# A change to a kernel

A Trainium2 kernel in raw Bass. Each change is traced through the code before it is run; then its result is given, and at the end why.

## The inputs

From the reference program:

~~~python
D_MODEL = 1024
BATCH = 1
SEQ = 512
DEPTH = 2
DEC_BATCH = 1
DEC_SEQ = 32
PAST_LEN = 1024
CHUNK = 64
POOL_WINDOWS = (2, 4, 8, 16)
POOL_GROUPS = len(POOL_WINDOWS)
POOL_WIDTH = D_MODEL // 2
POOL_GD = POOL_WIDTH // POOL_GROUPS
POOL_BUF = max(POOL_WINDOWS) - 1
RET_HEADS = 4
RET_DK = D_MODEL // 8
RET_DV = D_MODEL // 8
RET_WIDTH = RET_HEADS * RET_DV
N_BRANCH = 2
IN_WIDTH = POOL_WIDTH + 4 * RET_WIDTH + N_BRANCH * D_MODEL
D_FF = ((8 * D_MODEL // 3 + 127) // 128) * 128
N_MOD = 9
ROPE_BASE = 10000.0
EPS = 1e-6
kernel_name = "hybrid_pool_retention_streaming_step"
F32 = jnp.float32
_drawn_inputs = setup_inputs
def setup_inputs(seed: int = 0) -> dict:
    key = jax.random.key(seed)
    ks = jax.random.split(key, 24)
    D = D_MODEL
    def nrm(k, shape, s):
        return jax.random.normal(k, shape, jnp.float32) * s
    return {
        "x_prompt": nrm(ks[0], (BATCH, SEQ, D), 1.0),
        "x_sample": nrm(ks[1], (DEC_BATCH, DEC_SEQ, D), 1.0),
        "c_prompt": nrm(ks[2], (BATCH, D), 1.0),
        "c_sample": nrm(ks[3], (DEC_BATCH, D), 1.0),
        "cache_pool": nrm(ks[4], (DEPTH, DEC_BATCH, POOL_BUF, POOL_WIDTH), 1.0),
        "state_ret": nrm(ks[5], (DEPTH, DEC_BATCH, RET_HEADS, RET_DK, RET_DV), 0.3),
        "w_ada": nrm(ks[6], (DEPTH, D, N_MOD * D), 0.5 * D ** -0.5),
        "b_ada": nrm(ks[7], (DEPTH, N_MOD * D), 0.01),
        "norm_g": 1.0 + nrm(ks[8], (DEPTH, 3, D), 0.1),
        "w_up1": nrm(ks[9], (DEPTH, D, 2 * D_FF), D ** -0.5),
        "w_down1": nrm(ks[10], (DEPTH, D_FF, D), D_FF ** -0.5),
        "w_up2": nrm(ks[11], (DEPTH, D, 2 * D_FF), D ** -0.5),
        "w_down2": nrm(ks[12], (DEPTH, D_FF, D), D_FF ** -0.5),
        "w_in": nrm(ks[13], (DEPTH, D, IN_WIDTH), D ** -0.5),
        "pool_map": nrm(ks[14], (DEPTH, POOL_GROUPS, POOL_GD, POOL_GD), POOL_GD ** -0.5),
        "pool_scale": 1.0 + nrm(ks[15], (DEPTH, POOL_WIDTH), 0.1),
        "w_pool_out": nrm(ks[16], (DEPTH, POOL_WIDTH, D), POOL_WIDTH ** -0.5),
        "ret_gn": 1.0 + nrm(ks[17], (DEPTH, RET_WIDTH), 0.1),
        "w_ret_out": nrm(ks[18], (DEPTH, RET_WIDTH, D), RET_WIDTH ** -0.5),
        "w_o": nrm(ks[19], (DEPTH, D, D), D ** -0.5),
        "final_g": 1.0 + nrm(ks[20], (D,), 0.1),
    }
def setup_inputs(seed=0):
    import zlib
    import numpy as np
    out = dict(_drawn_inputs(seed))
    spreads = {}
    factors = {'ret_gn': 3.525}
    for name, (base, spread) in spreads.items():
        noise = np.random.default_rng([zlib.crc32(name.encode()), seed]).standard_normal(out[name].shape)
        drawn = base * np.exp(spread * noise) if base else spread * noise
        out[name] = __import__('jax').numpy.asarray(drawn.astype(out[name].dtype))
    for name, factor in factors.items():
        out[name] = (out[name] * factor).astype(out[name].dtype)
    return out
~~~

## The kernel

This version passes the check below. Parts that the changes do not touch are left out, as marked.

~~~python
from contextlib import ExitStack
import numpy as np
import concourse.bass as bass
from concourse import mybir
ALU = mybir.AluOpType
ACT = mybir.ActivationFunctionType
F32 = mybir.dt.float32
F32R = mybir.dt.float32r
P = 128
D = 1024
TP, TS = 512, 32
T = TP + TS
HT = T // 2
KD = D // P
DEPTH = 2
FF = 2816
HK = FF // P // 2
HEADS, DK = 4, 128
GROUPS, HALO = 4, 15
# ... lines 20 to 26 left out
CHUNKS = 6
# ... lines 28 to 32 left out
R_B, R_N, R_PS, R_GN, R_FG, R_ALL = 0, 72, 96, 100, 104, 112
R_CACHE = HALO * GROUPS
K_ID, K_ONE, K_EPS, K_COS, K_SIN = 0, 128, 256, 258, 258 + T
# ... lines 36 to 38 left out
K_ZETAS = K_ZETA + HEADS * JB
K_GBLK = K_ZETAS + HEADS
K_INV = K_GBLK + HEADS
# ... lines 42 to 47 stand in the diff
       ("head", 2), ("w", 1), ("norm", 1), ("split", 2), ("win", 3), ("g", 0), ("mean", 2), ("map", 0),
       ("var", 2), ("w", 0), ("head", 3), ("w", 1), ("gate", 0), ("norm", 2), ("split", 3), ("g", 1), ("ret", 0),
       ("mean", 3), ("w", 0), ("map", 1), ("var", 3), ("w", 1), ("norm", 3), ("gate", 1), ("ret", 1))
SLOTS = {}
for step_ in MID:
# ... lines 53 to 63 stand in the diff
    def __init__(self, start=0):
        self.n = start
# ... lines 66 to 71 left out
def trunk_kernel(nc, x_prompt, x_sample, c_prompt, c_sample, cache_pool, state_ret, w_ada, b_ada,
# ... lines 73 to 76 left out
    with ctx:
        def sb(name, shape, dt=F32, stack=ctx):
            return stack.enter_context(nc.sbuf_tensor(name, [P, *shape], dt))
        def sem(name):
            return ctx.enter_context(nc.semaphore(name))
# ... lines 82 to 88 left out
        vec_t = sb("vec_t", [DEPTH * R_ALL])
        cache_t = sb("cache_t", [DEPTH * R_CACHE])
        c_silu = sb("c_silu", [2 * KD])
        c_by = sb("c_by", [KD, 2])
# ... lines 93 to 100 left out
        with ExitStack() as st:
            rows_in = sb("rows_in", [DEPTH, 2, P], stack=st)
# ... lines 103 to 108 stand in the diff
            ada_acc = [sb(f"ada_acc{n}", [2, 512], stack=st) for n in range(2)]
        with ExitStack() as st:
            q = sb("q", [HEADS, T], stack=st)
            with ExitStack() as st2:
                k = sb("k", [HEADS, T], stack=st2)
                v = sb("v", [TOK, HEADS * DK], stack=st2)
                yp_hi, yp_lo = sb("yp_hi", [GROUPS, T], F32R, st2), sb("yp_lo", [GROUPS, T], F32R, st2)
                with ExitStack() as st3:
                    masked = sb("masked", [2, TP], stack=st3)
                    kz = sb("kz", [TOK, DK], stack=st3)
                    pf = sb("pf", [2, PW], stack=st3)
                    win = [sb(f"win{n}", [PW], stack=st3) for n in range(2)]
                    first = sb("first", [16], stack=st3)
                    gn_hi, gn_lo = sb("gn_hi", [T], F32R, st3), sb("gn_lo", [T], F32R, st3)
                    masked_s = sb("masked_s", [TS], stack=st3)
                    q_xi = sb("q_xi", [TS], stack=st3)
                    pool_rows = sb("pool_rows", [2, 512], stack=st3)
                m_hi, m_lo = sb("m_hi", [KD // 2, T], F32R, st2), sb("m_lo", [KD // 2, T], F32R, st2)
            ry_hi, ry_lo = sb("ry_hi", [HEADS, T], F32R, st), sb("ry_lo", [HEADS, T], F32R, st)
        acc = ctx.enter_context(nc.psum_tensor("acc", [P, 4, 512], F32))
        ps_mod = ctx.enter_context(nc.psum_tensor("ps_mod", [P, 512], F32))
        ps_misc = ctx.enter_context(nc.psum_tensor("ps_misc", [P, 512], F32))
        ps_sum = ctx.enter_context(nc.psum_tensor("ps_sum", [P, 2, 512], F32))
        ident = const[:, K_ID:K_ID + P]
# ... lines 133 to 136 left out
        rows_landed = sem("rows_landed")
        x_landed = sem("x_landed")
        raw_landed = [sem(f"raw_landed{p}") for p in range(2)]
# ... lines 140 to 146 stand in the diff
        c_ready = sem("c_ready")
        ones_ok = sem("ones_ok")
# ... lines 149 to 151 left out
        rows_copied = sem("rows_copied")
        c_ok = sem("c_ok")
        row_copied = sem("row_copied")
# ... lines 155 to 191 left out
            return prod[:, n % 2, :, :].rearrange("p a t -> p (a t)")
        def map_tile(g):
# ... lines 194 to 199 stand in the diff
            for r0, r1, t in ((R_B, R_N, b_ada[layer:layer + 1, :].rearrange("a (k f) -> (a k) f", f=P)),
                              (R_N, R_PS, norm_g[layer, :, :].rearrange("a (k f) -> (a k) f", f=P)),
                              (R_PS, R_GN, pool_scale[layer:layer + 1, :].rearrange("a (k f) -> (a k) f", f=P)),
                              (R_GN, R_FG, ret_gn[layer:layer + 1, :].rearrange("a (k f) -> (a k) f", f=P)),
                              (R_FG, R_ALL, final_g.rearrange("(k f) -> k f", f=P))):
                eng.dma_start(rows_in[r0:r1, layer, 0, :], t).then_inc(landed, 16)
            eng.dma_start(rows_in[0:R_CACHE, layer, 1, :],
                          cache_pool[layer, 0].rearrange("t (g f) -> (t g) f", f=P)).then_inc(landed, 16)
        block = ctx.enter_context(nc.Block())
        def tallies(count):
            return [Tally() for _ in range(count)]
        @block.sync
# ... lines 212 to 220 stand in the diff
                for dst, src in (first_part, second_part):
                    sp.dma_start(dst, src).then_inc(raw_landed[p], 16)
# ... lines 223 to 236 left out
            def ffn(layer, w_up, w_down, begun=0):
                for half in range(2):
                    for n in range(HK):
                        if half or n >= begun:
                            up((half + n) % 2, w_up, layer, half * HK + n)
# ... lines 242 to 255 stand in the diff
                sp.dma_start(s_old[:, :, :], state_ret.rearrange("l a h p n -> p l (a h) n")[:, layer])\
                    .then_inc(s_landed, 16)
                for kind, n in MID:
                    slot = SLOTS.get((kind, n))
# ... lines 260 to 286 left out
            for layer in range(DEPTH):
                layer_loads(layer)
            for t in range(TOK):
                sp.wait_ge(out_copied, t + 1)
                if t < JB:
                    sp.dma_start(y_prompt[0, t * P:(t + 1) * P, :], y_out[:, t % 2, :]).then_inc(out_done[t % 2], 16)
                else:
                    sp.dma_start(y_sample[0], y_out[0:TS, t % 2, :]).then_inc(out_done[t % 2], 16)
            sp.wait_ge(out_done[0], 16 * 3)
            sp.wait_ge(out_done[1], 16 * 2)
        @block.gpsimd
        def _(pool):
# ... lines 299 to 311 left out
            def turn(first=False, last=False):
                for n in range(KD if first else KD - 1):
                    square_part(n)
                if not first:
# ... lines 316 to 318 left out
                if not first:
# ... lines 320 to 337 left out
            def bring(layer, stage):
                for l, c in moved(layer, stage):
                    for kp in range(4):
                        slot = ada.n % RING
                        pool.wait_ge(ada_used, ada.at(1 - RING))
                        pool.dma_start(ada_raw[slot][:, :, :], ada_source(l, c, kp)).then_inc(ada_landed[slot], 16)
# ... lines 344 to 354 left out
        def _(pe):
# ... lines 356 to 358 left out
            mm = pe.matmul
# ... lines 360 to 367 left out
            def product(out, ws, xs, nk, ready=None):
                for kk in range(nk):
                    if ready is not None and kk in (0, nk - 1):
                        pe.wait_ge(u_ready, ready + (2 * kk if kk else 2 * nk - 4))
                    for n, (a, b) in enumerate(((0, 0), (0, 1), (1, 0))):
                        last = mm(out, ws(a, kk), xs(b, kk), start=(kk == 0 and n == 0),
# ... lines 374 to 381 left out
            def unit_half(p, hf, bank, follow=False, second=False):
                w = w_view(p, "p (b k n) -> p b k n", SLOT, b=2, k=KD)
                take(bank)
                if follow:
                    for kk in range(KD):
# ... lines 387 to 390 left out
                        for b in range(2):
                            for n, (c, d) in enumerate(((0, 0), (0, 1), (1, 0))):
                                last = mm(acc[:, 2 * bank + b, 0:HT], w[c][:, b, kk, :],
# ... lines 394 to 403 left out
            def block_unit(p, place=None):
                begin_unit()
                w = w_view(p, "p (b k n) -> p b k n", SLOT, b=2, k=KD)
                for hf in range(2):
# ... lines 408 to 412 left out
                    if place is not None:
                        mods(place[0], place[1] + hf)
            def mods(todo, place):
                n, behind = divmod(place - LATE - 3, 4)
                if behind or not 0 <= n < len(todo):
                    return
                ada.step(4)
                pe.wait_ge(ada_used, ada.at())
                c = todo[n][1]
                for g in range(2):
                    for b in range(4):
                        last = mm(mod_cols(c // CHUNKS, (c % CHUNKS) * 4 + b, 1)[:, 0, g:g + 1],
# ... lines 425 to 443 stand in the diff
                                     ident[0:2, 0:2], is_transpose=True, start=True, stop=True)
                last.then_inc(rows_turned, 1)
                ada.step(DIRECT)
            def column_sum(kk, *hfs):
                pe.wait_ge(sq_split, squares.at(1))
                squares.step()
                for hf in hfs:
                    for b, part in enumerate((h_hi, h_lo)):
                        last = mm(ps_sum[:, hf, 0:HT], ones[:, :], part[:, kk, cols(hf)],
                                  start=(kk == 0 and b == 0), stop=(kk == KD - 1 and b == 1))
# ... lines 454 to 459 stand in the diff
                take(p)
                for b in range(JB):
                    pe.matmul(acc[:, 2 * p, b * P:(b + 1) * P], x_in[:, b, kk * P:(kk + 1) * P], ident,
# ... lines 463 to 492 stand in the diff
                    u_first = u_t.at(1)
                    u_t.step(2 * HK)
                    for n in range(KD):
                        begin_unit()
                        w = w_view((half + 1 + n) % 2, "p (k n) -> p k n", HK * P, k=HK)
                        take(n % 2)
                        for hf in range(2):
                            last = product(acc[:, 2 * (n % 2) + hf, 0:HT], lambda a, kk: w[a][:, kk, :],
                                           parts(u_hi, u_lo, hf), HK,
# ... lines 502 to 508 left out
                        mods(todo, place + n)
            def head(hd):
# ... lines 511 to 513 left out
                for b in range(JB):
                    pe.matmul(acc[:, 0, b * P:(b + 1) * P], k[:, hd, b * P:(b + 1) * P], ident,
                              is_transpose=True, start=True, stop=True)
                done(0, pe.matmul(acc[0:TS, 1, 0:P], k[:, hd, TP:T], ident, is_transpose=True, start=True, stop=True))
                bank = (ps_mod, ps_misc)
# ... lines 519 to 521 left out
                def values(b):
                    mask_t.step()
                    pe.wait_ge(masked_ok, mask_t.at())
                    pe.matmul(ps_sum[:, 0, b * P:TP], v[:, b, own], masked[:, b % 2, 0:TP - b * P],
# ... lines 526 to 540 left out
                pe.matmul(ps_sum[0:TS, 1, 0:TS], k[:, hd, TP:T], q[:, hd, TP:T], start=True, stop=True)\
# ... lines 542 to 545 left out
                pe.matmul(ps_sum[:, 1, 64:64 + TS], v[0:TS, JB, own], masked_s[0:TS, :], start=True, stop=False)
                pe.matmul(ps_sum[:, 1, 64:64 + TS], s_old[:, hd, :], q_xi[:, :], start=False, stop=True)\
# ... lines 548 to 563 left out
            def middle():
# ... lines 565 to 608 left out
                for mh in range(2):
# ... lines 610 to 623 left out
                    def outs(i):
                        for e in range(2):
                            begin_unit()
                            w = w_view(e, "p (k n) -> p k n", 4 * 256, k=4)
                            for b in range(2):
# ... lines 629 to 640 left out
                                for kk in range(4):
                                    if kk == 3:
                                        pe.wait_ge(side_ready, side_t.at())
                                    for hf in range(2):
                                        for n, (c, d) in enumerate(((0, 0), (0, 1), (1, 0))):
                                            last = mm(acc[:, 2 * b + hf, 0:HT], w[c][:, kk, b * P:(b + 1) * P],
                                                      (m_hi, m_lo)[d][:, kk, cols(hf)],
                                                      start=(kk == 0 and n == 0), stop=(kk == 3 and n == 2))
                                done(b, last)
# ... lines 650 to 660 stand in the diff
                ffn(moved(layer, 2))
            column_sum(KD - 1, 1)
            for t in range(TOK):
# ... lines 664 to 671 left out
                for kk in range(KD):
                    last = pe.matmul(acc[0:rows, 2 * p + kk // 4, (kk % 4) * P:(kk % 4 + 1) * P],
                                     x[:, kk, t * P:t * P + rows], ident, is_transpose=True, start=True, stop=True)
                done(p, last)
        @block.scalar
        def _(act):
# ... lines 678 to 685 left out
            act.dma_start(const[:, 0:K_COS], consts[:, 0:K_COS]).then_inc(ident_in, 16)
            act.dma_start(x_in[:, 0:JB, :], x_prompt[0].rearrange("(b p) f -> p b f", p=P)).then_inc(x_landed, 16)
# ... lines 688 to 697 stand in the diff
                act.activation(w_hi[p][:, :], raw[p][:, :], ACT.Copy).then_inc(w_rounded, 1)
                lands[p].step()
# ... lines 700 to 709 left out
            def norm_root(hf):
                norms.step()
                act.wait_ge(sums_ready, norms.at())
                act.activation(rstd[:, hf * HT:(hf + 1) * HT], ps_sum[:, hf, 0:HT], ACT.Sqrt, scale=1.0 / D, bias=eps)\
                    .then_inc(root_ok, 1)
            def round_h(s, q):
                kk, half = q % KD, q // KD
                to = scaled_x(q)
                scale_t.step()
                act.wait_ge(scaled, scale_t.at())
                for a, b, g in own_spans(half):
                    last = act.activation(h_hi[:, kk, a:b], to[:, a - half * HT:b - half * HT], ACT.Identity,
                                          bias=coef[:, s, 0, kk, g:g + 1], scale=1.0)
                if kk % 2:
                    for a, b, g in own_spans(half):
                        part = to[:, a - half * HT:b - half * HT]
                        last = act.activation(part, part, ACT.Identity, bias=coef[:, s, 0, kk, g:g + 1], scale=1.0)
                last.then_inc(h_rounded, 1)
# ... lines 728 to 730 left out
            def turn(s, first=False):
                if not first:
                    last_square(0)
# ... lines 734 to 751 stand in the diff
                pairs[kk % 2].step()
                square(kk, (acc_free[kk % 2], pairs[kk % 2].at(1)))
# ... lines 754 to 765 stand in the diff
                    square(n, (acc_free[p], pairs[p].at(1)))
            def ffn(s, last_stage):
                def swish(p):
                    wait_group(p)
                    act.activation(acted[:, p, 0, :], acc[:, 2 * p, 0:HT], ACT.Silu).then_inc(acted_ok, 1)
                for half in range(2):
                    for n in range(HK):
                        if half == 0 and n == 0:
                            for q in range(KD, 2 * KD):
                                round_h(s, q)
# ... lines 776 to 779 left out
                            split(0)
# ... lines 781 to 784 left out
                        if n:
                            split((half + n + 1) % 2)
                        for hf in range(2):
                            swish(hf)
                    split(half)
                    for n in range(KD - half):
# ... lines 791 to 793 left out
                        if not (half == 1 and last_stage and n >= KD - 2):
                            split((half + 1 + n) % 2)
            def middle():
                def head(hd):
                    wait_group(0)
                    for b in range(JB):
                        act.activation(kz[:, b, :], acc[:, 0, b * P:(b + 1) * P], ACT.Copy,
                                       scale=const[:, K_ZETA + hd * JB + b:K_ZETA + hd * JB + b + 1])
                    act.activation(kz[0:TS, JB, :], acc[0:TS, 1, 0:P], ACT.Copy,
# ... lines 803 to 805 left out
                    act.activation(q[:, hd, 0:TP], ps_sum[:, 0, :], ACT.Copy)
                    act.activation(q[:, hd, TP:T], ps_sum[:, 1, 64:64 + TS], ACT.Copy).then_inc(y_copied, 1)
# ... lines 808 to 813 left out
                for kind, n in MID:
                    if kind == "w":
                        split(n)
                    if kind in ("split", "mean"):
                        gn_t.step()
                    if kind == "qk":
                        if n >= 2:
                            act.wait_ge(gn_split, gn_t.at())
                        for hf in range(2):
                            wait_group(hf)
                            z = tmp[:, hf, :].rearrange("p (a t) -> p a t", a=2)
                            act.activation(z[64:128], acc[0:64, 2 * hf:2 * hf + 2, 0:HT], ACT.Copy)
                            act.activation(z[0:64], acc[64:128, 2 * hf:2 * hf + 2, 0:HT], ACT.Copy)\
                                .then_inc(swapped, 1)
                    elif kind == "v":
                        for t in range(TOK):
                            p, rows = (n * TOK + t) % 2, (P if t < JB else TS)
                            wait_group(p)
                            act.activation(v[0:rows, t, n * 256:(n + 1) * 256], acc[0:rows, 2 * p, 0:256], ACT.Copy)\
                                .then_inc(acc_free[p], 1)
                    elif kind == "pool":
# ... lines 835 to 846 left out
                        for s in range(2):
                            last = act.activation(pool_rows[0:HALO, s, n * 256:(n + 1) * 256],
                                                  ps_misc[0:HALO, s * 256:(s + 1) * 256], ACT.Copy)
# ... lines 850 to 855 left out
                    elif kind == "map":
                        for e in range(2):
                            wait_group(e)
                            act.activation(halves(map_tile(2 * n + e)), pair_banks(e), ACT.Copy,
                                           scale=vec_t[:, bass.ds(layer_of[0] * R_ALL + (R_PS + 2 * n + e), 1)])\
# ... lines 861 to 871 left out
                    elif kind == "g":
                        for hf in range(2):
# ... lines 874 to 877 left out
                            act.activation(acted[:, hf, :, :], pair_banks(hf), ACT.Silu).then_inc(acc_free[hf], 1)
                gated_t.step(2)
                act.wait_ge(gated, gated_t.at())
                for mh in range(2):
                    def gate_out(i):
# ... lines 883 to 886 left out
                        split(0)
                        for hf in range(2):
                            wait_group(hf)
                        split(1)
# ... lines 891 to 894 left out
                    def outs(i):
                        for e in range(2):
# ... lines 897 to 901 left out
                            split(e)
# ... lines 903 to 906 left out
            for layer in range(DEPTH):
# ... lines 908 to 912 left out
                if layer == 0:
                    act.wait_ge(const_in, 16)
# ... lines 915 to 920 stand in the diff
                act.wait_ge(tails_out, layer * 32 + 64)
            last_square(0)
# ... lines 923 to 925 left out
            for t in range(TOK):
# ... lines 927 to 930 left out
                act.activation(y_out[0:rows, p, :].rearrange("p (b n) -> p b n", b=2), acc[0:rows, 2 * p:2 * p + 2, :],
                               ACT.Copy).then_inc(out_copied, 1)
            act.wait_ge(tails_out, 32 * DEPTH + 32)
            for p in range(2):
                act.wait_ge(s_out[p], 64 * DEPTH + 32)
        @block.vector
        def _(dve):
            unit, ada, pair0, pair1, norms, h_t, odd_t, rounded_t, u_t, swap_t, tails, mask_t, sc_t, y_t, \
                gn_t, sq_t, sums_t, gated_t, steps, chunk = tallies(20)
# ... lines 940 to 955 left out
            def split(p):
                dve.wait_ge(w_rounded, unit.at(1))
                dve.tensor_tensor(w_lo[p][:, :], raw[p][:, :], f(w_hi[p][:, :]), ALU.subtract).then_inc(w_split, 1)
                unit.step()
            def ada_rows(todo, place):
                n, kp = divmod(place, 4)
                if n >= len(todo):
                    return
                slot, to = ada.n % RING, ada_acc[n % 2]
                dve.wait_ge(ada_landed[slot], 16 * (ada.n // RING + 1 - (DIRECT - slot + RING - 1) // RING))
                if kp == 0 and chunk.n >= 2:
                    dve.wait_ge(mods_summed, chunk.at(-1))
                if kp:
                    dve.wait_ge(ada_used, ada.n)
                for e in range(2):
                    for g in range(2):
                        by = c_by[:, 2 * kp + e, g:g + 1]
                        if kp == 0 and e == 0:
                            step(dve.tensor_scalar(to[:, g, :], ada_raw[slot][:, e, :], by, None, ALU.mult))
# ... lines 975 to 977 left out
                        last = dve.scalar_tensor_tensor(to[:, g, :], ada_raw[slot][:, e, :], by, to[:, g, :],
                                                        ALU.mult, ALU.add)
                        if e and g:
                            last.then_inc(ada_used, 1)
                        else:
                            step(last)
                ada.step()
                if kp == 3:
# ... lines 986 to 993 stand in the diff
                    step(dve.tensor_tensor(mod_s[:, j:j + n, g], mod_cols(s, j, n)[:, :, g],
                                           vec_t[:, layer * R_ALL + R_B + 24 * s + j:layer * R_ALL + R_B + 24 * s + j + n],
                                           ALU.add))
                settled()
            def shift_scale(s, layer):
                bias_of(s, layer, 0, 2 * KD)
                o = layer * R_ALL + R_N + KD * s
                step(dve.tensor_copy(coef[:, s, 0, :, :], mod_s[:, 0:KD, :]))
                for g in range(2):
                    step(dve.scalar_tensor_tensor(coef[:, s, 1, :, g], mod_s[:, KD:2 * KD, g], 1.0,
                                                  vec_t[:, o:o + KD], ALU.add, ALU.mult))
                settled()
            def gate_of(s, layer):
                bias_of(s, layer, 2 * KD, KD)
# ... lines 1008 to 1018 stand in the diff
                step(dve.reciprocal(rstd[:, cols(hf)], rstd[:, cols(hf)]))
                settled()
            def make_h(s, half, after=None):
                def scale(q):
                    for a, b, g in own_spans(half):
                        last = dve.scalar_tensor_tensor(scaled_x(q)[:, a - half * HT:b - half * HT], x[:, q % KD, a:b],
                                                        coef[:, s, 1, q % KD, g:g + 1], rstd[:, a:b],
                                                        ALU.mult, ALU.mult)
                    last.then_inc(scaled, 1)
                q0 = half * KD
                if half:
                    dve.wait_ge(h_ready[0], h_t.at())
                scale(q0)
                for q in range(q0, q0 + KD, 2):
                    if q >= 4:
                        dve.wait_ge(h_ready[1], odd_t.at(q // 2 - 1))
                    scale(q + 1)
                    if q + 2 < q0 + KD:
                        if q >= 2:
                            dve.wait_ge(h_ready[0], h_t.at())
                        scale(q + 2)
                    h_t.step()
                    rounded_t.step()
                    dve.wait_ge(h_rounded, rounded_t.at())
                    rounded_t.step()
                    kk = q % KD
                    for a, b, g in own_spans(half):
                        last = dve.scalar_tensor_tensor(h_lo[:, kk, a:b], scaled_x(q)[:, a - half * HT:b - half * HT],
                                                        coef[:, s, 0, kk, g:g + 1], f(h_hi[:, kk, a:b]),
                                                        ALU.add, ALU.subtract)
                    last.then_inc(h_ready[0], 1)
                    if after is not None:
                        after(q)
                if half:
                    odd_t.step(KD)
                    dve.wait_ge(h_ready[1], odd_t.at())
            def half_x(hf, s):
                dve.wait_ge(acc_ready[1], pair1.at(1))
                pair1.step()
                for h, a, b, c, g in PARTS:
                    if h == hf:
                        last = dve.scalar_tensor_tensor(x[:, KD - 1, c:c + b - a], acc[:, 2 + hf, a:b],
                                                        coef[:, s, 2, KD - 1, g:g + 1], x[:, KD - 1, c:c + b - a],
                                                        ALU.mult, ALU.add)
                last.then_inc(acc_free[1], 1)
            def split_second():
                dve.wait_ge(w_rounded, unit.at(1))
                n = SLOT // 2
                dve.tensor_tensor(w_lo[1][:, 0:n], raw[1][:, 0:n], f(w_hi[1][:, 0:n]), ALU.subtract)\
                    .then_inc(second_begun, 1)
                dve.tensor_tensor(w_lo[1][:, n:SLOT], raw[1][:, n:SLOT], f(w_hi[1][:, n:SLOT]), ALU.subtract)\
# ... lines 1070 to 1089 stand in the diff
                dve.wait_ge(acc_ready[p], pairs[p].at(1))
                pairs[p].step()
                for hf, a, b, c, g in PARTS:
                    last = dve.scalar_tensor_tensor(x[:, n, c:c + b - a], acc[:, 2 * p + hf, a:b],
                                                    coef[:, s, 2, n, g:g + 1], x[:, n, c:c + b - a],
                                                    ALU.mult, ALU.add)
# ... lines 1096 to 1110 stand in the diff
                    u_t.step()
                    dve.wait_ge(acted_ok, u_t.at())
# ... lines 1113 to 1116 left out
                    two_parts(u_hi[:, n, cols(hf)], u_lo[:, n, cols(hf)], prod[:, p, 0, :], u_ready)
                def early(q):
# ... lines 1119 to 1136 stand in the diff
                        if n:
                            split((half + n + 1) % 2)
                        for hf in range(2):
                            evict(n, hf, hf)
                            due(todo, place + 2 * n + hf)
                    place += 2 * HK
                    split(half)
                    for n in range(KD - half):
                        update_x(n, n % 2, s)
                        if not (half == 1 and last_stage and n >= KD - 2):
                            split((half + 1 + n) % 2)
                        due(todo, place + n)
                due(todo, place + KD - 1)
                while sets_due:
                    coefficients()
            def due(todo, place):
                if sets_due and place % 4 == 3:
                    coefficients()
                ada_rows(todo, place)
            def window_means(g, b):
# ... lines 1157 to 1160 left out
                step(dve.tensor_tensor(first[:, :], src[:, HALO:HALO + 16],
# ... lines 1162 to 1166 left out
                step(dve.tensor_tensor(other[:, 0:16], first[:, :], pf[:, b, HALO:HALO + 16], ALU.subtract))
                settled()
                two_parts(yp_hi[:, g, :], yp_lo[:, g, :], other[:, 0:T], yp_ready)
            def head(hd, layer):
                for b in range(JB):
# ... lines 1172 to 1174 left out
                    dve.tensor_tensor(masked[:, b % 2, 0:n], const[:, K_MASK + hd * TP:K_MASK + hd * TP + n],
                                      (ps_mod, ps_misc)[b % 2][:, 0:n], ALU.mult).then_inc(masked_ok, 1)
                sc_t.step()
                dve.wait_ge(sc_ready, sc_t.at())
                dve.tensor_tensor(masked_s[0:TS, :], const[0:TS, K_MASK + hd * TP:K_MASK + hd * TP + TS],
                                  ps_sum[0:TS, 1, 0:TS], ALU.mult).then_inc(masked_ok, 1)
# ... lines 1181 to 1189 left out
            def middle(layer):
                for kind, n in MID:
                    if kind == "w":
                        split(n)
# ... lines 1194 to 1232 left out
                    elif kind == "split":
# ... lines 1234 to 1255 left out
                    elif kind == "gate":
                        settled()
                        for hf in range(2):
                            freed(hf)
                            for b in range(2):
                                hd = 2 * n + b
                                last = dve.scalar_tensor_tensor(q[:, hd, cols(hf)], q[:, hd, cols(hf)],
                                                                vec_t[:, bass.ds(layer * R_ALL + (R_GN + hd), 1)],
# ... lines 1264 to 1270 left out
                for mh in range(2):
                    def gate_out(i):
                        for p in range(2):
                            pairs[p].step()
                        split(0)
# ... lines 1276 to 1284 left out
                        split(1)
                    for i in range(4):
                        gate_out(i)
                    def outs(i):
                        for e in range(2):
# ... lines 1290 to 1294 left out
                            split(e)
                    for i in range(2):
                        outs(i)
            for layer in range(DEPTH):
# ... lines 1299 to 1305 stand in the diff
                turn(2, 1)
                ffn(2, moved(layer, 2), layer == DEPTH - 1)
                tails.step()
            half_x(0, 2)
            reciprocal_root(0)
            half_x(1, 2)
            for half in range(2):
                if half:
                    reciprocal_root(1)
                for kk in range(KD):
                    dve.scalar_tensor_tensor(x[:, kk, cols(half)], x[:, kk, cols(half)], vec_t[:, R_FG + kk:R_FG + kk + 1],
# ... lines 1317 to 1320 left out
_OUTS = [((1, TP, D), "float32"), ((1, TS, D), "float32"), ((DEPTH, 1, HALO, 512), "float32"),
         ((DEPTH, 1, HEADS, DK, DK), "float32"), ((DEPTH, 1, HALO, 512), "float32"),
         ((DEPTH, 1, HEADS, DK, DK), "float32")]
# ... lines 1324 to 1346 left out
def kernel(**inputs):
# ... lines 1348 to 1351 left out
    for name in _INS:
        a = np.ascontiguousarray(inputs[name])
        arrays[f"in_{name}"] = a
        args.append(nc.dram_tensor(f"in_{name}", a.shape, mybir.dt.from_np(a.dtype), kind="ExternalInput").ap())
    arrays["in_consts"] = constants()
    args.append(nc.dram_tensor("in_consts", (P, K_ALL), F32, kind="ExternalInput").ap())
    for i, (shape, dtype) in enumerate(_OUTS):
        args.append(nc.dram_tensor(f"out_{i}", shape, mybir.dt.from_np(np.dtype(dtype)), kind="ExternalOutput").ap())
    trunk_kernel(nc, *args)
    r = run_bass_kernel_spmd(nc, [arrays], core_ids=[0])
    return tuple(r.results[0][f"out_{i}"] for i in range(len(_OUTS)))
~~~

## The check

Each version is built for the chip and then run in the instruction-level simulator with its race detector on. The run must end, and the outputs must be finite and agree with the reference within bounds. A version can fail by a data race, a semaphore race, a deadlock, NaN or inf, wrong values, a read of memory that it has not written, or a refusal by the build. The simulator fills memory that was never written with NaN and refuses most reads of bytes that still belong to an earlier tile. The race detector takes semaphore waits and drains, with what follows from them, as order. Queue order serves between TensorE's matmuls and transposes, except in the row-tile case below; on another engine it does not order a compute instruction's write after an earlier compute instruction's read, whatever the distance. It also counts as data races, when nothing orders them, two engines on one PSUM bank and 32-partition quadrant, reads included; two matmuls from different row tiles of one tiling mode into one bank and quadrant; and two Pool instructions in which different Q7 cores both read or both write the same 16 partitions, the cores being counted from each operand's start partition. A wait on an engine's compute instruction covers its earlier compute instructions. Most reads of SBUF or PSUM bytes last written under another tensor's name are refused, padding included.

## Change 1, to the kernel above

~~~diff
--- before.py
+++ after.py
@@ -42,6 +42,7 @@
 K_ALL = K_INV + GROUPS * 16
 RING = 3
 DIRECT = 16
+FIRST_RING = 5
 MID = (("pool", 0), ("w", 0), ("qk", 0), ("w", 1), ("win", 0), ("win", 1), ("v", 0), ("w", 0), ("qk", 1),
        ("head", 0), ("w", 1), ("split", 0), ("pool", 1), ("mean", 0), ("w", 0), ("qk", 2), ("var", 0), ("head", 1),
        ("w", 1), ("norm", 0), ("split", 1), ("win", 2), ("v", 1), ("mean", 1), ("w", 0), ("qk", 3), ("var", 1),
@@ -53,11 +54,8 @@
     if step_[0] in ("qk", "v", "pool", "map", "g"):
         SLOTS[step_] = len(SLOTS) % 2
 def moved(layer, stage):
-    first = {(0, 0): (0, 4), (0, 2): (1, 0), (1, 0): (1, CHUNKS)}.get((layer, stage))
-    if first is None:
-        return ()
-    last = CHUNKS if stage else 3 * CHUNKS
-    return tuple((first[0], c) for c in range(first[1], last))
+    first, last = ((4, 16), (16, 24), (24, 36), (36, 36))[2 * layer + stage // 2]
+    return tuple(divmod(c, 3 * CHUNKS) for c in range(first, last))
 PLACES = 4 * HK + 2 * KD
 LATE = 3
 class Tally:
@@ -103,6 +101,8 @@
             x_in = sb("x_in", [TOK, D], stack=st)
             y_out = sb("y_out", [2, D], stack=st)
             mod_row = sb("mod_row", [4, 512], stack=st)
+            c_rows = sb("c_rows", [P], stack=st)
+            more_raw = [sb(f"more_raw{n}", [2, 512], stack=st) for n in range(FIRST_RING - RING)]
         with ExitStack() as st:
             u_hi, u_lo = sb("u_hi", [HK, T], F32R, st), sb("u_lo", [HK, T], F32R, st)
             ada_raw = [sb(f"ada_raw{n}", [2, 512], stack=st) for n in range(RING)]
@@ -140,7 +140,9 @@
         w_rounded = sem("w_rounded")
         w_split = sem("w_split")
         second_begun = sem("second_begun")
-        ada_first = [sem(f"ada_first{n}") for n in range(RING)]
+        ada_first = [sem(f"ada_first{n}") for n in range(FIRST_RING)]
+        c_landed = sem("c_landed")
+        c_turned = sem("c_turned")
         ada_landed = [sem(f"ada_landed{n}") for n in range(RING)]
         ada_used = sem("ada_used")
         mods_summed = sem("mods_summed")
@@ -194,6 +196,9 @@
             return prod[:, g % 2, :, :].rearrange("p a t -> p (a t)")
         def mod_cols(s, j=0, n=24):
             return ps_mod[:, 48 * s + 2 * j:48 * s + 2 * (j + n)].rearrange("p (j g) -> p j g", g=2)
+        first_raw = ada_raw + more_raw
+        def first_bank(c):
+            return (ps_misc[:, :], ps_sum[:, 0, :], ps_misc[:, :], ps_mod[:, :])[c]
         def ada_source(layer, c, kp):
             return w_ada.rearrange("l (k p) n -> p l k n", p=P)[:, layer, 2 * kp:2 * kp + 2, c * 512:(c + 1) * 512]
         def load_vectors(eng, layer, landed):
@@ -212,9 +217,7 @@
         def _(sp):
             unit, = tallies(1)
             for n, t in enumerate((c_prompt, c_sample)):
-                sp.dma_start(rows_in[R_CACHE + n * KD:R_CACHE + (n + 1) * KD, 0, 1, :],
-                             t.rearrange("a (k f) -> (a k) f", f=P)).then_inc(rows_landed, 16)
-            load_vectors(sp, 0, rows_landed)
+                sp.dma_start(c_rows[n * KD:(n + 1) * KD, :], t.rearrange("a (k f) -> (a k) f", f=P)).then_inc(c_landed, 16)
             def load(p, first_part, second_part):
                 if unit.n >= 2:
                     sp.wait_ge(w_split, unit.at(-1))
@@ -242,14 +245,17 @@
                     for n in range(KD):
                         rows((half + 1 + n) % 2, w_down, layer, half * HK, HK, n * P, P)
             def direct(n):
-                if n >= RING:
-                    sp.wait_ge(ada_used, n - RING + 1)
-                sp.dma_start(ada_raw[n % RING][:, :, :], ada_source(0, n // 4, n % 4)).then_inc(ada_first[n % RING], 16)
+                if n >= FIRST_RING:
+                    sp.wait_ge(ada_used, n - FIRST_RING + 1)
+                sp.dma_start(first_raw[n % FIRST_RING][:, :, :], ada_source(0, n // 4, n % 4))\
+                    .then_inc(ada_first[n % FIRST_RING], 16)
             def layer_loads(layer):
                 if layer == 0:
                     for n in range(DIRECT):
                         direct(n)
-                        if n == RING - 1:
+                        if n == FIRST_RING - 1:
+                            load_vectors(sp, 0, rows_landed)
+                        if n == 12:
                             for j in range(2):
                                 up(j, w_up1, 0, j)
                 ffn(layer, w_up1, w_down1, 0 if layer else 2)
@@ -425,19 +431,19 @@
                                   ada_acc[n % 2][:, g, b * P:(b + 1) * P], const[:, K_ONE:K_ONE + 1],
                                   start=True, stop=True)
                 last.then_inc(mods_summed, 1)
-            def direct_rows():
-                pe.wait_ge(c_ready, 1)
-                for c in range(DIRECT // 4):
-                    if c >= 2:
-                        pe.wait_ge(row_copied, c - 1)
-                    for kp in range(4):
-                        n = 4 * c + kp
-                        pe.wait_ge(ada_first[n % RING], 16 * (n // RING + 1))
-                        for e in range(2):
-                            last = mm((ps_misc, ps_mod)[c % 2][0:2, :], c_by[:, 2 * kp + e, :],
-                                      ada_raw[n % RING][:, e, :], start=(kp == 0 and e == 0),
-                                      stop=(kp == 3 and e == 1))
-                        last.then_inc(ada_used, 1)
+            def direct_rows(c):
+                if c == 0:
+                    pe.wait_ge(c_ready, 1)
+                if c == 2:
+                    pe.wait_ge(row_copied, 1)
+                for kp in range(4):
+                    n = 4 * c + kp
+                    pe.wait_ge(ada_first[n % FIRST_RING], 16 * (n // FIRST_RING + 1))
+                    for e in range(2):
+                        last = mm(first_bank(c)[0:2, :], c_by[:, 2 * kp + e, :], first_raw[n % FIRST_RING][:, e, :],
+                                  start=(kp == 0 and e == 0), stop=(kp == 3 and e == 1))
+                    last.then_inc(ada_used, 1)
+            def turn_rows():
                 pe.wait_ge(row_copied, DIRECT // 4)
                 for j in range(DIRECT):
                     last = pe.matmul(mod_cols(0, j, 1)[:, 0, :], mod_row[0:2, j // 4, (j % 4) * P:(j % 4 + 1) * P],
@@ -454,6 +460,10 @@
                     if kk == KD - 1:
                         last.then_inc(sums_ready, 1)
             pe.wait_ge(ident_in, 16)
+            pe.wait_ge(c_landed, 16 * 2)
+            pe.matmul(ps_mod[:, 0:2 * KD], c_rows[0:2 * KD, :], ident[0:2 * KD, 0:2 * KD], is_transpose=True,
+                      start=True, stop=True).then_inc(c_turned, 1)
+            direct_rows(0)
             pe.wait_ge(x_landed, 16 * 2)
             for kk in range(KD):
                 p = kk % 2
@@ -463,30 +473,28 @@
                               is_transpose=True, start=True, stop=True)
                 done(p, pe.matmul(acc[:, 2 * p + 1, 0:TS], x_in[0:TS, JB, kk * P:(kk + 1) * P], ident[0:TS, 0:TS],
                                   is_transpose=True, start=True, stop=True))
-            pe.wait_ge(rows_landed, 16 * (2 + 6 * DEPTH))
+            pe.wait_ge(rows_landed, 16 * 6 * DEPTH)
             for layer in range(DEPTH):
-                pe.matmul(ps_misc[:, layer * 192:layer * 192 + R_ALL], rows_in[0:R_ALL, layer, 0, :],
+                pe.matmul(ps_sum[:, 1, layer * 192:layer * 192 + R_ALL], rows_in[0:R_ALL, layer, 0, :],
                           ident[0:R_ALL, 0:R_ALL], is_transpose=True, start=True, stop=True)
-                n = R_CACHE + (2 * KD if layer == 0 else 0)
-                last = pe.matmul(ps_misc[:, layer * 192 + R_ALL:layer * 192 + R_ALL + n], rows_in[0:n, layer, 1, :],
+                n = R_CACHE
+                last = pe.matmul(ps_sum[:, 1, layer * 192 + R_ALL:layer * 192 + R_ALL + n], rows_in[0:n, layer, 1, :],
                                  ident[0:n, 0:n], is_transpose=True, start=True, stop=True)
             last.then_inc(rows_t, 1)
+            direct_rows(1)
+            direct_rows(2)
             def ffn(todo):
                 for half in range(2):
-                    place = half * (2 * HK + KD)
+                    place = half * (2 * HK + KD) - 4
                     for n in range(HK):
                         if half == 0 and n == 0:
                             begin_unit()
                             unit_half(0, 0, 0, follow=True)
-                            mods(todo, place)
                             pe.wait_ge(second_begun, seconds.at(1))
                             seconds.step()
                             unit_half(1, 0, 1, second=True)
-                            mods(todo, place + 1)
                             unit_half(0, 1, 0, follow=True)
-                            mods(todo, place + 2)
                             unit_half(1, 1, 1)
-                            mods(todo, place + 3)
                         elif half or n > 1:
                             block_unit((half + n) % 2, (todo, place + 2 * n))
                     place += 2 * HK
@@ -650,11 +658,14 @@
                     for i in range(2):
                         outs(i)
             pe.wait_ge(ones_ok, 1)
+            pe.wait_ge(rows_copied, 2 * DEPTH)
+            pe.wait_ge(row_copied, 2)
             for kk in range(KD):
                 column_sum(kk, 0, 1)
             for layer in range(DEPTH):
                 if layer == 0:
-                    direct_rows()
+                    direct_rows(3)
+                    turn_rows()
                 ffn(moved(layer, 0))
                 layers_begun[0] = 1
                 middle()
@@ -688,10 +699,10 @@
             act.dma_start(x_in[0:TS, JB, :], x_sample[0]).then_inc(x_landed, 16)
             load_vectors(act, 1, rows_landed)
             layer_of = [0]
-            def copy_rows():
-                for c in range(DIRECT // 4):
-                    act.wait_ge(ada_used, 4 * (c + 1))
-                    act.activation(mod_row[0:2, c, :], (ps_misc, ps_mod)[c % 2][0:2, :], ACT.Copy).then_inc(row_copied, 1)
+            def copy_row(c):
+                act.wait_ge(ada_used, 4 * (c + 1))
+                act.activation(mod_row[0:2, c, :], first_bank(c)[0:2, :], ACT.Copy).then_inc(row_copied, 1)
+            def rest_of_const():
                 act.dma_start(const[:, K_COS:K_ALL], consts[:, K_COS:K_ALL]).then_inc(const_in, 16)
             def split(p):
                 act.wait_ge(raw_landed[p], lands[p].at(1) * 32)
@@ -734,18 +745,18 @@
                 norm_root(0)
                 if first:
                     norm_root(1)
-                    copy_rows()
+                    split(0)
+                    split(1)
+                    copy_row(3)
+                    rest_of_const()
                 for q in (0, 1):
                     round_h(s, q)
-                if first:
-                    split(0)
-                else:
+                if not first:
                     last_square(1)
-                for q in (2, 3, 4, 5):
+                for q in (2, 3, 4, 5, 6, 7):
                     round_h(s, q)
-                split(1)
-                for q in (6, 7):
-                    round_h(s, q)
+                    if q == 5 and s != 1 and not first:
+                        split(1)
                 if not first:
                     norm_root(1)
             for kk in range(KD):
@@ -754,12 +765,12 @@
             act.wait_ge(rows_t, 1)
             for layer in range(DEPTH):
                 o = layer * 192
-                act.activation(vec_t[:, layer * R_ALL:(layer + 1) * R_ALL], ps_misc[:, o:o + R_ALL], ACT.Copy)\
+                act.activation(vec_t[:, layer * R_ALL:(layer + 1) * R_ALL], ps_sum[:, 1, o:o + R_ALL], ACT.Copy)\
                     .then_inc(rows_copied, 1)
                 act.activation(cache_t[:, layer * R_CACHE:(layer + 1) * R_CACHE],
-                               ps_misc[:, o + R_ALL:o + R_ALL + R_CACHE], ACT.Copy).then_inc(rows_copied, 1)
-            act.activation(c_silu[:, :], ps_misc[:, R_ALL + R_CACHE:R_ALL + R_CACHE + 2 * KD], ACT.Silu)\
-                .then_inc(c_ok, 1)
+                               ps_sum[:, 1, o + R_ALL:o + R_ALL + R_CACHE], ACT.Copy).then_inc(rows_copied, 1)
+            copy_row(1)
+            copy_row(2)
             def down_steps(n, p, last_half):
                 wait_group(p)
                 if last_half:
@@ -915,6 +926,8 @@
                 turn(1)
                 for n in range(KD, 2 * KD):
                     round_h(1, n)
+                    if n == KD + 3:
+                        split(1)
                 middle()
                 turn(2)
                 ffn(2, layer == DEPTH - 1)
@@ -986,8 +999,8 @@
                     chunk.step()
                     filled(*todo[n])
             def filled(layer, c):
-                if c % CHUNKS == CHUNKS - 1:
-                    sets_due.append((layer, c // CHUNKS, chunk.n))
+                if c % CHUNKS in (3, 5):
+                    sets_due.append((layer, c // CHUNKS, c % CHUNKS, chunk.n))
             sets_due = []
             def bias_of(s, layer, j, n):
                 for g in range(2):
@@ -1008,11 +1021,12 @@
                 step(dve.tensor_scalar(coef[:, s, 2, :, :], mod_s[:, 2 * KD:, :], 0.5, None, ALU.mult))
                 settled()
             def coefficients():
-                layer, s, chunks = sets_due.pop(0)
+                layer, s, c, chunks = sets_due.pop(0)
                 dve.wait_ge(mods_summed, chunks)
-                if (layer, s) != (0, 0):
+                if c == 3:
                     shift_scale(s, layer)
-                gate_of(s, layer)
+                else:
+                    gate_of(s, layer)
             def reciprocal_root(hf):
                 norms.step()
                 dve.wait_ge(root_ok, norms.at())
@@ -1070,20 +1084,21 @@
                     .then_inc(w_split, 1)
                 unit.step()
             def turn(s, before=None):
-                def first_split(q):
-                    if before is None and q == 2:
-                        split(0)
+                def second_half(q):
+                    if before is not None and q == 2:
+                        half_x(1, before)
                 if before is not None:
                     half_x(0, before)
                 reciprocal_root(0)
                 if before is None:
                     reciprocal_root(1)
+                    split(0)
+                    split_second()
                     dve.wait_ge(rows_turned, 1)
                     shift_scale(0, 0)
-                else:
-                    half_x(1, before)
-                make_h(s, 0, first_split)
-                split_second()
+                make_h(s, 0, second_half)
+                if s != 1 and before is not None:
+                    split_second()
                 if before is not None:
                     reciprocal_root(1)
             def update_x(n, p, s):
@@ -1096,15 +1111,15 @@
                 last.then_inc(acc_free[p], 1)
             dve.wait_ge(ident_in, 16)
             dve.tensor_copy(ones[:, :], const[:, K_ONE:K_ONE + P]).then_inc(ones_ok, 1)
+            dve.wait_ge(c_ok, 1)
+            dve.tensor_copy(c_by[:, :, :], c_silu[:, :].rearrange("p (g k) -> p k g", g=2)).then_inc(c_ready, 1)
+            dve.wait_ge(c_ready, 1)
             for kk in range(KD):
                 p = kk % 2
                 dve.wait_ge(acc_ready[p], pairs[p].at(1))
                 pairs[p].step()
                 dve.tensor_copy(x[:, kk, 0:TP], acc[:, 2 * p, :])
                 dve.tensor_copy(x[:, kk, TP:T], acc[:, 2 * p + 1, 0:TS]).then_inc(acc_free[p], 1)
-            dve.wait_ge(c_ok, 1)
-            dve.tensor_copy(c_by[:, :, :], c_silu[:, :].rearrange("p (g k) -> p k g", g=2)).then_inc(c_ready, 1)
-            dve.wait_ge(c_ready, 1)
             ada.step(DIRECT)
             def ffn(s, todo, last_stage):
                 def evict(n, hf, p):
@@ -1119,18 +1134,14 @@
                     if q == KD + 2:
                         evict(0, 0, 0)
                 for half in range(2):
-                    place = half * (2 * HK + KD)
+                    place = half * (2 * HK + KD) - 4
                     for n in range(HK):
                         if half == 0 and n == 0:
                             make_h(s, 1, early)
                             evict(1, 0, 1)
-                            due(todo, place)
-                            due(todo, place + 1)
                             evict(0, 1, 0)
-                            due(todo, place + 2)
                             split(0)
                             evict(1, 1, 1)
-                            due(todo, place + 3)
                             continue
                         if half == 0 and n == 1:
                             continue
@@ -1299,7 +1310,7 @@
                 turn(0, None if layer == 0 else 2)
                 ffn(0, moved(layer, 0), False)
                 turn(1, 0)
-                make_h(1, 1)
+                make_h(1, 1, lambda q: split_second() if q == KD + 4 else None)
                 if layer == 0:
                     dve.wait_ge(const_in, 16)
                 middle(layer)
~~~

### Trace

1. Hunks in order.
- Constants: `FIRST_RING = 5`.
- `moved` now cuts chunks (4,16), (16,24), (24,36), (36,36) over the four (layer, stage) pairs.
- SBUF: `c_rows` (512 B) and two `more_raw` (4096 B each) join the `x_in` stack.
- Semaphores: `ada_first` grows to 5; `c_landed` and `c_turned` are new.
- Helpers: `first_raw` and `first_bank(c)` = ps_misc, ps_sum bank 0, ps_misc, ps_mod.
- SP: c goes to `c_rows` under `c_landed`; `load_vectors` moves after direct 4; the two `up` loads move after direct 12; the direct ring is five deep.
- PE: `direct_rows(c)` takes one chunk; `turn_rows` is separate; c is transposed into ps_mod columns 0..15 with `c_turned`; `direct_rows(0)` runs before the x transposes; row transposes go to ps_sum bank 1; chunks 1 and 2 follow; `mods` places shift by -4; two waits precede the column sums; chunk 3 and `turn_rows` follow them.
- ACT: `copy_rows` becomes `copy_row(c)` and `rest_of_const`; the order in `turn` changes; row copies read ps_sum; the `c_silu` activation goes; `copy_row(1)` and `copy_row(2)` are added; one `split(1)` is added in the layer loop.
- DVE: `filled` and `coefficients` handle shift/scale and gate separately; the splits in `turn` move; the `c_ok` wait and `c_by` copy move ahead of the x copies; `due` places shift by -4; `make_h(1, 1, ...)` gets a callback.

2. Do the new SBUF names overlap the raw buffers that are live at the same time? The printed `x_in` stack holds rows_in 2·2·128·4 = 2048, x_in 5·1024·4 = 20480 (TOK being 5), y_out 8192, mod_row 4·512·4 = 8192, c_rows 512 and more_raw 8192: 47616 bytes. In the next stack, u_hi and u_lo take 2·11·544·4 = 47872 before `ada_raw` starts. If both stacks start at the same base, `more_raw` ends 256 bytes below `ada_raw[0]`. In that stack the overlap is with u_hi/u_lo only, which are written much later. This closes.

3. Is the c transpose legal and fed? SP writes `c_rows[0:8]` and `c_rows[8:16]`, 16 on `c_landed` for each. PE waits `c_landed` >= 32 and `ident_in` >= 16. The matmul takes 16 partitions of `c_rows` and a 16x16 identity, and writes ps_mod[:, 0:16] in fp32, within one bank. It increments `c_turned` to 1. The operands are legal and the bytes are written under their own name.

4. Who reads ps_mod[:, 0:16] and waits for `c_turned`? `c_turned` appears in two added lines: the declaration `c_turned = sem("c_turned")` and `.then_inc(c_turned, 1)` on PE. No added line waits on it. The name is new, so no left-out, unchanged line can wait on it either. The transposed c is therefore read by nothing that waits on `c_turned`.

5. Who writes `c_silu` and increments `c_ok`? In the old version it was `act.activation(c_silu[:, :], ps_misc[:, R_ALL + R_CACHE:...], ACT.Silu)` with `.then_inc(c_ok, 1)`. That statement is removed. The lines added in that ACT hunk are the two ps_sum sources, `copy_row(1)` and `copy_row(2)`. Could the replacement sit elsewhere on ACT? The hunk headers say -688,10 +699,10, then -734,18 +745,18, then -754,12 +765,12, all with offset 11 and equal counts, so nothing is inserted between them. The next ACT hunk (-915 +926) adds only the `n == KD + 3` split. No printed line of the new version increments `c_ok`.

6. Effect on DVE. After the `ones` copy it meets `dve.wait_ge(c_ok, 1)`. `c_ok` stays 0, so the `c_by` copy and its `.then_inc(c_ready, 1)` never issue, nor does any x copy behind them.

7. Effect on PE. After the c transpose comes `direct_rows(0)`, whose first line is `pe.wait_ge(c_ready, 1)`. `c_ready` stays 0. The x transposes stand behind it, so `acc_ready` gets nothing and `ada_used` stays 0.

8. Effect on SP. direct(0)..direct(4) fill `first_raw[0..4]` without a wait, then `load_vectors` issues. direct(5) needs `ada_used` >= 5 - 5 + 1 = 1, which only the direct matmuls supply. SP stops. ACT later waits `rows_t` >= 1, which PE increments after the x transposes, so it stops too. Pool's `bring` needs `ada_used` near 14. All engines are blocked.

9. Could a left-out line raise `c_ok` after all? A second, independent count settles this without it: `row_copied`. It is incremented in `copy_row(c)`, and the calls are `copy_row(1)`, `copy_row(2)` and, in `turn` under `first`, `copy_row(3)`. `copy_row` is a new name, so unchanged lines cannot call it. `copy_row(0)` is never called. The total is 3, while `turn_rows` has `pe.wait_ge(row_copied, DIRECT // 4)`, that is 4. The old version had exactly four increments from its loop against the same 4. So even with `c_ok` supplied, PE would stop in `turn_rows`, `rows_turned` would never rise, and DVE would stay at `dve.wait_ge(rows_turned, 1)`. `mod_row[:, 0, :]` also has no writer.

10. Remaining places, first the banks. Chunk 0 is in ps_misc, chunk 1 in ps_sum bank 0 and the rows in ps_sum bank 1, so ACT reading bank 1 does not collide with PE writing bank 0. Column sums write both ps_sum banks after `rows_copied` >= 4 and `row_copied` >= 2. With calls 1, 2, 3, the second increment is copy_row(2), which comes after copy_row(1), so the bank 0 read is covered. Chunk 2 overwrites ps_misc once `row_copied` >= 1; with chunk 0 never copied, its row would be lost.

11. Ring handover to Pool, taking `Tally.at(k)` as n + k. Slot 0 was last used by direct n = 15 (15 % 5 = 0), and Pool's n = 18 waits for `ada_used` >= 16. Slot 1 was last used by 11 and n = 16 waits for 14. Slot 2 was last used by 12 and n = 17 waits for 15. All are covered.

12. Places. Skipping n = 0 and n = 1 makes n = 2 land on place 0 with the -4. The last place is 22 + 8 - 4 + 22 + 7 = 55, or 56 places and 14 chunks; the largest todo is 12. PE sums chunk 11 at place 3 + 3 + 44 = 50, within range. The SP loads for `up` come after direct(12), which needs `ada_used` >= 8, supplied by chunks 0 and 1 before ACT's first `split(0)`. This adds no further cycle.

13. Does a race or a bad read come before the stop? Before the block, PE has written only ps_mod, DVE only `ones`, and SP distinct raw buffers, `rows_in` and `c_rows`. Nothing printed reads them unordered, and no NaN is consumed because `c_by` is never reached.

14. Weighing. The lost `c_silu` activation leaves `c_ok` at 0 and blocks DVE, then PE, on every schedule. The missing `copy_row(0)` is a second certain stop behind it. Forecast: the run ends in a deadlock near the start, with DVE at `c_ok` and PE at `c_ready`.

Verdict before the run: it deadlocks (chance of passing: 2 in 100).

### Result

The version deadlocked.

~~~text
DeadlockException: Deadlock detected!
simulate(): machine quiescent with 22 timeline(s) still parked — deadlock:
  core 0 I-1301: parked on SemWait { wait: SyncWait { sync_type: semaphore, id: 121, ant_name: Some("c_ready"), wait_mode: sem_ge_imm, wait_value: Some(1), wait_reg: None }, receive_overhead_ns: 12 }
  core 0 I-21051: parked on SemWait { wait: SyncWait { sync_type: semaphore, id: 125, ant_name: Some("acc_free0"), wait_mode: sem_ge_imm, wait_value: Some(2), wait_reg: None }, receive_overhead_ns: 8 }
  core 0 I-22977: parked on SemWait { wait: SyncWait { sync_type: semaphore, id: 129, ant_name: Some("c_ok"), wait_mode: sem_ge_imm, wait_value: Some(1), wait_reg: None }, receive_overhead_ns: 7 }
  core 0 I-66: parked on SemWait { wait: SyncWait { sync_type: semaphore, id: 119, ant_name: Some("ada_used"), wait_mode: sem_ge_imm, wait_value: Some(1), wait_reg: None }, receive_overhead_ns: 0 }
  core 0 I-774: parked on SemWait { wait: SyncWait { sync_type: semaphore, id: 134, ant_name: Some("x_squared"), wait_mode: sem_ge_imm, wait_value: Some(1), wait_reg: None }, receive_overhead_ns: 35 }
[cut]
~~~

## Trying a fix

Steps 4, 5 and 9 found it: DVE parks at `c_ok` >= 1, PE at `c_ready` >= 1, SP at `ada_used` >= 1. The patch supplies the activation and `copy_row(0)`. Another cycle: `half_x(1, before)` at q == 2 follows `round_h(2)`, which follows ACT's `last_square(1)`, likely waiting for `half_x`.

~~~diff
--- before.py
+++ after.py
@@ -760,4 +760,7 @@
                 if not first:
                     norm_root(1)
+            act.wait_ge(c_turned, 1)
+            act.activation(c_silu[:, :], ps_mod[:, 0:2 * KD], ACT.Silu).then_inc(c_ok, 1)
+            copy_row(0)
             for kk in range(KD):
                 pairs[kk % 2].step()
@@ -1086,5 +1089,5 @@
             def turn(s, before=None):
                 def second_half(q):
-                    if before is not None and q == 2:
+                    if before is not None and q == 0:
                         half_x(1, before)
                 if before is not None:
~~~

`c_ok` now releases DVE, then PE, and the four `copy_row` calls reach the 4 in `turn_rows`; the second covers ps_sum bank 0 before the column sums. With q == 0, `half_x(1, before)` needs only `round_h(0)`, so ACT can reach `round_h(2)`. The x transposes still precede the squares. The remaining risk is the order of Pool's left-out lines and the moved splits; it is moderate. Chance of passing: 77 in 100.

The patched version passed the check.

The run confirms that both hunks together pass; the patched version was not run on a chip. The first hunk cures the stop and gives up nothing of the change. The second, not tested alone, rests partly on the left-out body of `last_square`; it keeps `half_x(1, before)` inside `make_h`, one pass of its loop earlier. The forecast's "needs only `round_h(0)`" leaves out `dve.wait_ge(acc_ready[1], pair1.at(1))`.

## Why change 1 failed

A wait for 1 on a semaphore that nothing raises cannot end; the rule comes from the code. Before the change, the activation out of ps_misc both wrote `c_silu` and raised `c_ok`, and the loop in `copy_rows` made all four increments of `row_copied`.

The second rule, which likely applies further on, where this run did not get, is that two in-order engines stop when each waits for something that the other issues later. The old `half_x(1, before)` stood ahead of `make_h`, so ACT's `last_square(1)` had its data before `round_h` of 2.

A chip would hang too at the first stop; the Trainium skill's page on debugging hangs lists unsatisfiable semaphore waits as a cause.

The trace in hindsight. Steps 5 to 7 decided it, with step 8's wait of SP at direct(5).

Step 8 is false on ACT: "ACT later waits `rows_t` >= 1 ... so it stops too". The square loop comes first, and a wait on `acc_free0` >= 2 is parked, likely there. The step also names `bring`'s `ada_used` wait for Pool, while the message shows a wait on `x_squared` >= 1, likely Pool's and ahead of `bring`.

Step 9's second fault, three `row_copied` against 4, is real by count and gone in the patched version.

The trace likely missed a third. With `q == 2`, DVE waits for `h_rounded` of q = 2 before its callback, while ACT runs `last_square(1)` before `round_h` of 2. If that waits for `half_x(1, before)`, both stop. No run reached this with `q == 2`, and the body is left out.

To carry over. When a change moves an operand's staging to a new buffer and semaphore, check that what reads the new buffer still exists and is ordered behind the new semaphore's increment or another that covers it, that each kept wait still has its increment, and count the calls when a loop is split into single calls. When work moves into a callback, check that what the callback waits behind does not itself wait for that work.
